# mLSTM normaliser updates: which PSUM bank holds them, and the VectorE ordering in the chunk step

A Trainium2 kernel in raw Bass, reviewed for correctness before it was run.

## The reference

~~~python
import math
import jax, jax.numpy as jnp
from jax import lax
import numpy as np
D_MODEL = 1024
BATCH = 1
SEQ = 1024
DEPTH = 1
M_HEADS = 4
M_QK_DIM = 128
M_V_DIM = 256
M_QK = M_HEADS * M_QK_DIM
M_WIDTH = M_HEADS * M_V_DIM
M_CHUNK = 64
CONV_WIDTH = 4
A_HEADS = 8
A_HEAD_DIM = 64
A_V_DIM = 2 * A_HEAD_DIM
A_QK = A_HEADS * 2 * A_HEAD_DIM
A_WIDTH = A_HEADS * A_V_DIM
Q_BLOCK = 128
ROPE_THETA = 500000.0
ROPE_DIMS = A_HEAD_DIM // 4
EPS = 1e-6
SPLIT_SIZES = (2 * M_QK, M_WIDTH, 4 * M_HEADS, M_WIDTH, M_WIDTH, A_QK, A_QK, A_WIDTH, A_WIDTH, 2 * D_MODEL)
IN_COLS = sum(SPLIT_SIZES)
kernel_name = "hybrid_mlstm_diffattn_gated_block"
def _rmsnorm(x, g):
    xf = x.astype(jnp.float32)
    y = xf * lax.rsqrt(jnp.mean(xf * xf, axis=-1, keepdims=True) + EPS)
    return (y * g.astype(jnp.float32)).astype(x.dtype)
def _rope_partial(x):
    S = x.shape[-2]
    half = ROPE_DIMS // 2
    inv = ROPE_THETA ** (-jnp.arange(0, ROPE_DIMS, 2, dtype=jnp.float32) / ROPE_DIMS)
    ang = jnp.arange(S, dtype=jnp.float32)[:, None] * inv[None, :]
    cos, sin = jnp.cos(ang), jnp.sin(ang)
    xf = x.astype(jnp.float32)
    x1, x2, rest = xf[..., :half], xf[..., half:ROPE_DIMS], xf[..., ROPE_DIMS:]
    out = jnp.concatenate([x1 * cos - x2 * sin, x2 * cos + x1 * sin, rest], axis=-1)
    return out.astype(x.dtype)
def _centred_dwconv(x, w, b):
    C = x.shape[-1]
    left = CONV_WIDTH // 2
    y = lax.conv_general_dilated(x, w[:, None, :].astype(x.dtype), window_strides=(1,),
                                 padding=[(left, CONV_WIDTH - 1 - left)],
                                 dimension_numbers=('NWC', 'WIO', 'NWC'), feature_group_count=C)
    return y + b.astype(x.dtype)
def _mlstm_chunkwise(q, k, v, i_pre, log_f):
    N, H, S, dk = q.shape
    dv = v.shape[-1]
    L = M_CHUNK
    nc = S // L
    f32 = jnp.float32
    q = q.astype(f32) * (dk ** -0.5)
    def chunk(t):
        return jnp.moveaxis(t.astype(f32).reshape(t.shape[:2] + (nc, L) + t.shape[3:]), 2, 0)
    qc, kc, vc, ic = chunk(q), chunk(k), chunk(v), chunk(i_pre)
    ac = jnp.cumsum(chunk(log_f), axis=-1)
    causal = jnp.tril(jnp.ones((L, L), dtype=bool))
    def body(carry, xs):
        C, n, m = carry
        qb, kb, vb, ib, ab = xs
        D = ab[..., :, None] - ab[..., None, :] + ib[..., None, :]
        D = jnp.where(causal, D, -jnp.inf)
        inter = ab + m[..., None]
        mj = jnp.maximum(inter, jnp.max(D, axis=-1))
        w_inter = jnp.exp(inter - mj)
        s = jnp.einsum('nhjd,nhsd->nhjs', qb, kb) * jnp.exp(D - mj[..., None])
        num = w_inter[..., None] * jnp.einsum('nhjd,nhde->nhje', qb, C) + jnp.einsum('nhjs,nhse->nhje', s, vb)
        den = w_inter * jnp.einsum('nhjd,nhd->nhj', qb, n) + jnp.sum(s, axis=-1)
        h = num / jnp.maximum(jnp.abs(den), jnp.exp(-mj))[..., None]
        A = ab[..., -1]
        g = A[..., None] - ab + ib
        m_new = jnp.maximum(A + m, jnp.max(g, axis=-1))
        wk = jnp.exp(g - m_new[..., None])
        decay = jnp.exp(A + m - m_new)
        C_new = decay[..., None, None] * C + jnp.einsum('nhs,nhsd,nhse->nhde', wk, kb, vb)
        n_new = decay[..., None] * n + jnp.einsum('nhs,nhsd->nhd', wk, kb)
        return (C_new, n_new, m_new), h
    init = (jnp.zeros((N, H, dk, dv), f32), jnp.zeros((N, H, dk), f32), jnp.zeros((N, H), f32))
    _, hs = lax.scan(body, init, (qc, kc, vc, ic, ac))
    return jnp.moveaxis(hs, 0, 2).reshape(N, H, S, dv)
def _diff_attention(q, k, v, lam):
    B, H, _, S, dh = q.shape
    nb = S // Q_BLOCK
    scale = dh ** -0.5
    qb = jnp.moveaxis(q.reshape(B, H, 2, nb, Q_BLOCK, dh), 3, 0)
    def block(qblk):
        s = jnp.einsum('bhcqd,bhckd->bhcqk', qblk, k).astype(jnp.float32) * scale
        p = jax.nn.softmax(s, axis=-1)
        a = p[:, :, 0] - lam * p[:, :, 1]
        return jnp.einsum('bhqk,bhke->bhqe', a, v.astype(jnp.float32))
    out = lax.map(block, qb)
    return jnp.moveaxis(out, 0, 2).reshape(B, H, S, 2 * dh).astype(v.dtype)
def _layer(x, layer_idx, pre_g, w_in, conv_w, conv_b, gate_b, m_norm_g, lambda_qk, a_norm_g,
           w_branch_m, w_branch_a, b_merge, w_out, post_g):
    B, S, _ = x.shape
    xn = _rmsnorm(x, pre_g)
    proj = xn @ w_in
    cuts = [int(c) for c in np.cumsum(SPLIT_SIZES)[:-1]]
    m_qk, m_v, m_g, m_o, m_z, a_q, a_k, a_v, a_z, g_merge = jnp.split(proj, cuts, axis=-1)
    m_qk = jax.nn.silu(_centred_dwconv(m_qk, conv_w, conv_b))
    mq, mk = jnp.split(m_qk, 2, axis=-1)
    mq = mq.reshape(B, S, M_HEADS, M_QK_DIM).transpose(0, 2, 1, 3)
    mk = mk.reshape(B, S, M_HEADS, M_QK_DIM).transpose(0, 2, 1, 3)
    mv = m_v.reshape(B, S, M_HEADS, M_V_DIM).transpose(0, 2, 1, 3)
    gates = (m_g.reshape(B, S, 4, M_HEADS) + gate_b).astype(jnp.float32).transpose(2, 0, 3, 1)
    i_fw, f_fw, i_bw, f_bw = gates[0], gates[1], gates[2], gates[3]
    q2 = jnp.concatenate([mq, jnp.flip(mq, 2)], axis=0)
    k2 = jnp.concatenate([mk, jnp.flip(mk, 2)], axis=0)
    v2 = jnp.concatenate([mv, jnp.flip(mv, 2)], axis=0)
    i2 = jnp.concatenate([i_fw, jnp.flip(i_bw, -1)], axis=0)
    lf2 = jax.nn.log_sigmoid(jnp.concatenate([f_fw, jnp.flip(f_bw, -1)], axis=0))
    h2 = _mlstm_chunkwise(q2, k2, v2, i2, lf2)
    h = h2[:B] + jnp.flip(h2[B:], 2)
    h = _rmsnorm(h.transpose(0, 2, 1, 3), m_norm_g.reshape(M_HEADS, M_V_DIM)).astype(x.dtype)
    h_a = jax.nn.sigmoid(m_o) * h.reshape(B, S, M_WIDTH) * jax.nn.silu(m_z)
    aq = _rope_partial(a_q.reshape(B, S, A_HEADS, 2, A_HEAD_DIM).transpose(0, 2, 3, 1, 4))
    ak = _rope_partial(a_k.reshape(B, S, A_HEADS, 2, A_HEAD_DIM).transpose(0, 2, 3, 1, 4))
    av = a_v.reshape(B, S, A_HEADS, A_V_DIM).transpose(0, 2, 1, 3)
    lam_init = 0.8 - 0.6 * math.exp(-0.3 * layer_idx)
    lq = lambda_qk.astype(jnp.float32)
    lam = jnp.exp(jnp.sum(lq[0] * lq[1])) - jnp.exp(jnp.sum(lq[2] * lq[3])) + lam_init
    o = _diff_attention(aq, ak, av, lam)
    o = _rmsnorm(o, a_norm_g).astype(jnp.float32) * (1.0 - lam_init)
    o = o.astype(x.dtype).transpose(0, 2, 1, 3).reshape(B, S, A_WIDTH)
    h_b = o * jax.nn.silu(a_z)
    g = jax.nn.sigmoid(g_merge + b_merge)
    g_a, g_b = jnp.split(g, 2, axis=-1)
    y = g_a * (h_a @ w_branch_m) + g_b * (h_b @ w_branch_a)
    out = y @ w_out
    return x + _rmsnorm(out, post_g)
def setup_inputs(seed: int = 0) -> dict:
    key = jax.random.key(seed)
    ks = jax.random.split(key, 16)
    f32 = jnp.float32
    nrm = lambda k, shp, s: (jax.random.normal(k, shp, f32) * s)
    x = nrm(ks[0], (BATCH, SEQ, D_MODEL), 1.0)
    pre_norm_g = 1.0 + nrm(ks[1], (DEPTH, D_MODEL), 0.02)
    w_in = nrm(ks[2], (DEPTH, D_MODEL, IN_COLS), D_MODEL ** -0.5)
    conv_w = nrm(ks[3], (DEPTH, CONV_WIDTH, 2 * M_QK), CONV_WIDTH ** -0.5)
    conv_b = nrm(ks[4], (DEPTH, 2 * M_QK), 0.02)
    f_base = jnp.linspace(3.0, 6.0, M_HEADS, dtype=f32)
    zero = jnp.zeros((M_HEADS,), f32)
    gate_base = jnp.stack([zero, f_base, zero, f_base])[None]
    gate_b = gate_base + nrm(ks[5], (DEPTH, 4, M_HEADS), 0.1)
    m_norm_g = 1.0 + nrm(ks[6], (DEPTH, M_WIDTH), 0.02)
    lambda_qk = nrm(ks[7], (DEPTH, 4, A_HEAD_DIM), 0.1)
    a_norm_g = 1.0 + nrm(ks[8], (DEPTH, A_V_DIM), 0.02)
    w_branch_m = nrm(ks[9], (DEPTH, M_WIDTH, D_MODEL), M_WIDTH ** -0.5)
    w_branch_a = nrm(ks[10], (DEPTH, A_WIDTH, D_MODEL), A_WIDTH ** -0.5)
    b_merge = nrm(ks[11], (DEPTH, 2 * D_MODEL), 0.02)
    w_out = nrm(ks[12], (DEPTH, D_MODEL, D_MODEL), D_MODEL ** -0.5)
    post_norm_g = 1.0 + nrm(ks[13], (DEPTH, D_MODEL), 0.02)
    return {"x": x, "pre_norm_g": pre_norm_g, "w_in": w_in, "conv_w": conv_w, "conv_b": conv_b,
            "gate_b": gate_b, "m_norm_g": m_norm_g, "lambda_qk": lambda_qk, "a_norm_g": a_norm_g,
            "w_branch_m": w_branch_m, "w_branch_a": w_branch_a, "b_merge": b_merge, "w_out": w_out,
            "post_norm_g": post_norm_g}
def reference(x, pre_norm_g, w_in, conv_w, conv_b, gate_b, m_norm_g, lambda_qk, a_norm_g,
              w_branch_m, w_branch_a, b_merge, w_out, post_norm_g):
    for l in range(DEPTH):
        x = _layer(x, l, pre_norm_g[l], w_in[l], conv_w[l], conv_b[l], gate_b[l], m_norm_g[l],
                   lambda_qk[l], a_norm_g[l], w_branch_m[l], w_branch_a[l], b_merge[l], w_out[l],
                   post_norm_g[l])
    return x
_drawn_inputs = setup_inputs
def setup_inputs(seed=0):
    import zlib
    import numpy as np
    out = dict(_drawn_inputs(seed))
    spreads = {}
    factors = {'conv_b': 7.969, 'm_norm_g': 7.125, 'a_norm_g': 4.69, 'b_merge': 8.0, 'post_norm_g': 3.88}
    for name, (base, spread) in spreads.items():
        noise = np.random.default_rng([zlib.crc32(name.encode()), seed]).standard_normal(out[name].shape)
        drawn = base * np.exp(spread * noise) if base else spread * noise
        out[name] = __import__('jax').numpy.asarray(drawn.astype(out[name].dtype))
    for name, factor in factors.items():
        out[name] = (out[name] * factor).astype(out[name].dtype)
    return out
~~~

## The kernel before

This version failed with a data race:

~~~text
PsumBankConflict: PSUM bank conflict (core 0): DVE READ(ps) and the earlier PE WRITE(ps) both use PSUM bank 7, partitions 0-31, and nothing orders them: the earlier instruction is PE instruction #638 and engine DVE is only synchronized with PE instructions through #632. Two engines may not access one 2048-byte PSUM bank within the same 32-partition quadrant at the same time, reads included and whether or not their bytes overlap (here partitions 0-127 on PE and 0-127 on DVE): the bank is one single-ported RAM per partition and the hardware does not arbitrate. On trn2 the NEFF runs to completion and NRT reports TRAINIUM_NC_ERROR_TYPE_PSUM_COLLISION (NRT_EXEC_COMPLETED_WITH_ERR, code 1004), a colliding read can return corrupted data and a colliding Activation or DVE write is mostly dropped; measured for every pairing of a PE write, an Activation read or write and a DVE read or write in one block, clean across quadrants and across banks. Order the two with a semaphore wait, or put them on different banks. (neuron-cc's scheduler fences such pairs, in a pass concourse does not run; Tile serializes the accesses to each PSUM bank.)
Prior Instruction I-1759 :  PE Matmult out=[dt.float32@ps_set+3584:[[4096, 128], [1, 258]]] in=[dt.float32r@v_split_set+1806:[[4128, 128], [1, 258]], dt.float32r@pt_split_set+384:[[512, 128], [1, 128]]] start_tensor_calc=False stop_tensor_calc=True tile_size=(128, 128) tile_position=(0, 0)  update:S[intra_done]++1
[cut]
~~~

Parts that the change does not touch are left out, as marked.

~~~python
import math
from contextlib import ExitStack
import numpy as np
import concourse.bass as bass
from concourse import mybir
P = 128
D = 1024
S = 1024
KT = D // P
ST = S // P
HALF = 512
MH, MQK, MV = 4, 128, 256
NC = S // P
AH, AD, AV = 8, 64, 128
CONV = 4
THETA, ROPE = 500000.0, AD // 4
EPS = 1e-6
LAM_INIT = 0.8 - 0.6 * math.exp(-0.3 * 0)
MASKED = -1e30
LARGEST = 80.0
SPLITS = (2 * MH * MQK, MH * MV, 4 * MH, MH * MV, MH * MV, 2 * AH * AD, 2 * AH * AD, AH * AV, AH * AV, 2 * D)
C_MQK, C_MV, C_MG, C_MO, C_MZ, C_AQ, C_AK, C_AV, C_AZ, C_GM, IN_COLS = (
    int(c) for c in np.cumsum((0,) + SPLITS))
G_M = 8
G_A = G_M + 8 * MH
G_GL = G_A + 4 * (AH - 1)
G_G = G_GL + 4
G_FA = G_G + 8
G_FB = G_FA + KT
G_O = G_FB + KT
G_END = G_O + KT
F32 = mybir.dt.float32
F32R = mybir.dt.float32r
ALU = mybir.AluOpType
ACT = mybir.ActivationFunctionType
AX_X = mybir.AxisListType.X
PASSES = ((0, 0), (0, 1), (1, 0))
QUARTER = 2 * P
QUARTERS = D // QUARTER
AHEAD = 6
SPLIT_K = 2
K_ID, K_REV, K_MASK, K_COS, K_SIN = 0, P, 2 * P, 4 * P, 4 * P + S
K_END = 4 * P + 2 * S
Q_B, Q_WINTER, Q_EMJ, Q_WK = range(4)
Q_ALL = 4
ROWS = 32 + MH
V_CW, V_CB, V_MG = 0, CONV * 2 * MH, (CONV + 1) * 2 * MH
V_BM, V_AG, V_ROWS = V_MG + KT, V_MG + 3 * KT, V_MG + 3 * KT + 1
PREP_DVE = ("wg_zero", "wg_hi", "wg_lo", "vecs", "conv0", "again", "bmerge", "pick",
# ... lines 50 to 52 left out
PREP_ACT = ("lam_exp", "exp_f", "ln_f", "decay", "w_inter", "emj", "w_k")
N_SMALL = 13
# ... lines 55 to 64 left out
V_ROUND = (0, 3)
# ... lines 66 to 70 left out
def hybrid_block(nc, x, pre_norm_g, w_in, conv_w, conv_b, gate_b, m_norm_g, lambda_qk, a_norm_g,
                 w_branch_m, w_branch_a, b_merge, w_out, post_norm_g, consts, out):
    ctx = ExitStack()
    with ctx:
        def sb(name, shape, dt=F32, at=ctx):
            return at.enter_context(nc.sbuf_tensor(name, shape, dt))
        def sem(name):
            return ctx.enter_context(nc.semaphore(name))
        def signal(name, per_head=1, base=0):
            return Signal(sem(name), per_head, base)
        spill_m = nc.dram_tensor("spill_m", [KT, P, S], F32, kind="Internal").ap()
        spill_a = nc.dram_tensor("spill_a", [KT, P, S], F32, kind="Internal").ap()
        m_rows = nc.dram_tensor("m_rows", [2, MH, S], F32, kind="Internal").ap()
        spill_g = nc.dram_tensor("spill_g", [2 * KT, P, S], F32, kind="Internal").ap()
# ... lines 85 to 147 left out
        kT = sb("k_split", [P, 2, S], F32R, at=m_scope)
        kseq = sb("k_seq", [P, NC, P], at=m_scope)
        vS = sb("v_split", [P, 2, NC, MV + 2], F32R, at=m_scope)
        ab = sb("sigmoid_work", [P, 2, S], at=m_scope)
# ... lines 152 to 160 left out
        dsm = sb("den", [P, 3, 2], at=m_scope)
        hc = sb("head_cols", [P, 16, Q_ALL], at=m_scope)
        hd = sb("head_decay", [P, 16], at=m_scope)
        hg = sb("head_gain", [P, 2], at=m_scope)
# ... lines 165 to 201 left out
        ps = ctx.enter_context(nc.psum_tensor("ps", [P, 8, HALF], F32))
# ... lines 203 to 249 left out
        upd_done = signal("upd_done", 7)
        intersc_done = signal("intersc_done", 7)
        num_done = signal("num_done", 8)
        den_chain = signal("den_chain", 24)
# ... lines 254 to 307 left out
        def _(sp):
# ... lines 309 to 334 left out
            for dst, src in small:
                sp.dma_start(dst, src, allow_slow_non_contiguous=True).then_inc(small_loaded, 16)
            assert len(small) == N_SMALL
            load_weights(0, 0, 0, 0, w_in_v, C_MQK)
# ... lines 339 to 372 left out
            with sp.Fori(0, MH - 1) as h:
                m_head(h, False)
            m_head(MH - 1, True)
            def store_a(h, n):
                sp.wait_ge(a_ost.sem, a_ost.after(h, 2 * n + 1))
# ... lines 378 to 384 left out
            def a_tiles(h, first):
                for j, c in enumerate((C_AQ, C_AK, C_AV, C_AZ)):
# ... lines 387 to 389 left out
                    if not first:
                        store_a(h - 1, j)
            a_tiles(0, True)
            with sp.Fori(1, AH - 1) as h:
                a_tiles(h, False)
# ... lines 395 to 455 left out
        def _(pool):
            def split_weights(base, per_head, h, j):
                g, b = tile_no(base, per_head, h, j)
                if isinstance(g, int) and g < 2:
                    pool.wait_ge(raw_loaded[b], 16)
                    for k in range(0, KT, SPLIT_K):
                        ks_ = slice(k, k + SPLIT_K)
                        hi = pool.tensor_tensor(wsp[b][:, 0, ks_], raw[b][:, ks_],
                                                ones[:, 0:1].unsqueeze(2).to_broadcast([P, SPLIT_K, P]), ALU.mult)
                    hi.then_inc(w_first, 1)
                    pool.wait_ge(w_first, g + 1)
# ... lines 467 to 502 left out
            def w_arguments(h):
                pool.wait_ge(w_arg_loaded, 32 * h + 32)
                for r in range(2):
                    for c in range(0, NC, 2):
                        at = w_arg[:, r, c * P:(c + 2) * P].rearrange("p (c j) -> p c j", c=2)
                        w = pool.tensor_tensor(at, masks_f[:, r].unsqueeze(1).to_broadcast([P, 2, P]), at, ALU.subtract)
                w.then_inc(w_arg_set, 1)
            w_arguments(0)
# ... lines 511 to 527 left out
            def split_out(n, j):
# ... lines 529 to 535 left out
                for k in range(0, KT, SPLIT_K):
                    ks_ = slice(k, k + SPLIT_K)
                    hi = pool.tensor_tensor(wo[n % 2][:, 0, ks_, cols], raw[b][:, ks_],
                                            ones[:, 0:1].unsqueeze(2).to_broadcast([P, SPLIT_K, P]), ALU.mult)
                hi.then_inc(w_first, 1)
                pool.wait_ge(w_first, 2 + 2 * n + j + 1)
# ... lines 542 to 550 left out
        def _(pe):
            def proj_half(base, per_head, h, j, half, moving=xs, amid=None, amid_at=KT // 2, begin=0, end=KT):
# ... lines 553 to 564 left out
                if end == KT:
                    mm.then_inc(proj_done, 1)
            def product(dst, st, mv, start=True, stop=True):
                for n, (a, b) in enumerate(PASSES):
                    mm = pe.matmul(dst, st(a), mv(b), start=(start and n == 0), stop=(stop and n == 2))
# ... lines 570 to 585 left out
                                       start=(k == 0 and n == 0), stop=(k == KT - 1 and n == 2))
                return mm
            pe.wait_ge(first_loaded, 16 * 2)
            pe.wait_ge(consts_set, 2)
            for half in range(2):
                mm = pe.matmul(ps[:, 6 + half, :], ones[0:1, :], pre_row[:, half * HALF:(half + 1) * HALF],
                               start=True, stop=True)
            mm.then_inc(gain_done, 1)
            for t in range(ST // 2):
                x_transposes(t)
            pe.wait_ge(small_loaded, 16 * N_SMALL)
            pe.wait_ge(gain_set, 1)
            pe.transpose(ps[:, 7, 0:V_ROWS], vrows[:], ident[0:V_ROWS, 0:V_ROWS]).then_inc(prep_pe, 1)
            pe.wait_ge(x_lo, ST)
            pe.wait_ge(prep_dve, prep_dve_at("wg_lo"))
            gate_products(0, 0, KT // 2)
            x_transposes(4)
            gate_products(0, KT // 2, KT)
            x_transposes(5)
            proj_half(0, 0, 0, 0, 0, end=KT // 2)
            x_transposes(6)
            proj_half(0, 0, 0, 0, 0, begin=KT // 2)
            x_transposes(7)
            pe.wait_ge(x_lo, 2 * ST)
            pe.wait_ge(prep_dve, prep_dve_at("vecs"))
            gate_products(1, 0, KT).then_inc(prep_pe, 1)
            proj_half(0, 0, 0, 0, 1)
            for j in range(1, 6):
                proj_half(0, 0, 0, j, 0)
                proj_half(0, 0, 0, j, 1)
            pe.wait_ge(prep_act, prep_act_at("decay"))
            for m in range(MH):
                for r in range(2):
                    at = 256 + 2 * NC * m + NC * r
                    mm = pe.matmul(ps[:, 7, at:at + NC], pick[:, r, m, :], r_dec[:], start=True, stop=True)
            mm.then_inc(prep_pe, 1)
            pe.wait_ge(prep_act, prep_act_at("w_k"))
            for q, row in enumerate((r_i, r_winter, r_t, r_wk)):
                for c in range(NC):
                    mm = pe.transpose(ps[:, 2 + q, c * ROWS:(c + 1) * ROWS], row[:, c * P:(c + 1) * P],
                                      ident[0:ROWS, 0:ROWS])
            mm.then_inc(prep_pe, 1)
            for half in range(2):
                proj_half(0, 0, 0, 6, half)
            pe.wait_ge(prep_dve, prep_dve_at("decay_all"))
            pe.matmul(ps[:, 7, 0:NC * Q_ALL * MH], rev[:], colrev[:].rearrange("p c q m -> p (c q m)"),
                      start=True, stop=True).then_inc(prep_pe, 1)
            def tr_round(h, k, srcs, first=False):
                bank = (7, 2)[k % 2]
                if not first:
                    pe.wait_ge(tr_read.sem, tr_read.after(h, k) - 2)
                for q, src in enumerate(srcs):
                    mm = pe.transpose(ps[:, bank, q * P:(q + 1) * P], src, ident[:])
                mm.then_inc(tr_done.sem, 1)
            def k_rounds(h):
                pe.wait_ge(conv_dve.sem, conv_dve.after(h + 1, 11))
                for i in range(2):
                    tr_round(h, 6 + i, [qkf[:, 1, c * P:(c + 1) * P] for c in range(4 * i, 4 * i + 4)])
            def v_rounds(h, e, first=False):
                g, _ = tile_no(G_M, 8, h, 6 + e)
                pe.wait_ge(proj_read, 2 * g + 2)
                for i in range(2):
                    tr_round(h, 4 + 4 * e + i, [vz[:, e, c * P:(c + 1) * P] for c in range(4 * i, 4 * i + 4)], first)
            def chunk(r, t):
                return t if r == 0 else NC - 1 - t
            def m_scores(h, t):
                if t == 0:
                    pe.wait_ge(qk_lo.sem, qk_lo.after(h, 1))
                    pe.wait_ge(tr_read.sem, tr_read.after(h - 1, 9))
                else:
                    pe.wait_ge(score_kept.sem, score_kept.after(h, t - 1))
                for r in range(2):
                    c = chunk(r, t)
                    sl = slice(c * P, (c + 1) * P)
                    mm = product(ps[:, 2, r * P:(r + 1) * P], lambda a: kT[:, a, sl], lambda b: qT[:, b, sl])
                mm.then_inc(score_done.sem, 1)
            def n_updates(h):
                pe.wait_ge(hcols.sem, hcols.after(h, 0))
                for c in range(NC):
                    at = MV + 4 + 2 * c
                    pe.matmul(ps[:, 7, at:at + 2], kseq[:, c], hc[:, c:16 - c:15 - 2 * c, Q_WK], start=True, stop=True)
            def m_products(h, t):
                if t > 0:
                    pe.wait_ge(clo_done.sem, clo_done.after(h, t - 1))
                    pe.wait_ge(num_done.sem, num_done.after(h, t - 1))
                    for r in range(2):
                        c = chunk(r, t)
                        sl = slice(c * P, (c + 1) * P)
                        mm = product(ps[:, (5, 3)[r], 0:MV + 2], lambda a: qT[:, a, sl], lambda b: cs[:, b, r, :])
                    mm.then_inc(inter_done.sem, 1)
                if t < NC - 1:
                    pe.wait_ge(kwlo_done.sem, kwlo_done.after(h, t))
                    if t > 0:
                        pe.wait_ge(state_done.sem, state_done.after(h, t - 1))
                    for r in range(2):
                        c = chunk(r, t)
                        mm = product(ps[:, 6, r * MV:(r + 1) * MV], lambda a: kw[:, a, r, :],
                                     lambda b: vS[:, b, c, 0:MV])
                    mm.then_inc(upd_done.sem, 1)
                pe.wait_ge(ptlo_done.sem, ptlo_done.after(h, t))
                for r in range(2):
                    c = chunk(r, t)
                    mm = product(ps[:, (4, 7)[r], 0:MV + 2], lambda a: pt[:, a, r, :], lambda b: vS[:, b, c, :])
                mm.then_inc(intra_done.sem, 1)
            def h_rounds(h, e):
                for i in range(2):
                    tr_round(h, 2 * e + i, [hacc[:, c, e * P:(e + 1) * P] for c in range(4 * i, 4 * i + 4)],
                             first=(e == 0))
            def m_head(h, last):
                proj_half(G_M, 8, h, 0, 0, amid=lambda: v_rounds(h - 1, 1))
                m_scores(h, 0)
                n_updates(h)
                for t in range(NC):
                    proj_half(G_M, 8, h, (t + 1) // 2, (t + 1) % 2)
                    m_products(h, t)
                    if t + 1 < NC // 2:
                        m_scores(h, t + 1)
                proj_half(G_M, 8, h, 4, 1)
                proj_half(G_M, 8, h, 5, 0)
                pe.wait_ge(num_done.sem, num_done.after(h, NC - 1))
                pe.wait_ge(hs_done.sem, hs_done.after(h))
                h_rounds(h, 0)
                proj_half(G_M, 8, h, 5, 1)
                h_rounds(h, 1)
                for half in range(2):
                    proj_half(G_M, 8, h, 6, half)
                proj_half(G_M, 8, h, 7, 0, amid=None if last else lambda: v_rounds(h, 0), amid_at=5)
                proj_half(G_M, 8, h, 7, 1, amid=None if last else lambda: k_rounds(h), amid_at=7)
            pe.wait_ge(prep_dve, prep_dve_at("col_bw"))
            proj_half(0, 0, 0, 7, 0, amid=lambda: v_rounds(-1, 0, first=True))
            proj_half(0, 0, 0, 7, 1, amid=lambda: k_rounds(-1))
            with pe.Fori(0, MH - 1) as h:
                m_head(h, False)
            m_head(MH - 1, True)
            def a_scores(h, q):
                if q == 0:
                    pe.wait_ge(k_doubled, 32 * h + 32)
                    pe.wait_ge(a_qk_lo.sem, a_qk_lo.after(h, 3))
                for c in range(2):
                    if q > 0:
                        pe.wait_ge(a_exp.sem, a_exp.after(h, 2 * (q - 1) + c))
                    elif not is_zero(h):
                        pe.wait_ge(a_exp.sem, a_exp.after(h, c) - 2)
                    for i in range(2):
                        for b in range(2):
                            mm = pe.matmul(ps[:, 2 + 2 * c + i, :], qs[:, c, q * P:(q + 1) * P],
                                           ks[:, c, b, i * HALF:(i + 1) * HALF], start=(b == 0), stop=(b == 1))
                    mm.then_inc(a_score.sem, 1)
            def a_round(h, k, srcs, first=False):
                if not first:
                    pe.wait_ge(a_tr_read.sem, a_tr_read.after(h, k) - 1)
                for n, src in enumerate(srcs):
                    mm = pe.transpose(ps[:, 6, n * P:(n + 1) * P], src, ident[:])
                mm.then_inc(a_tr.sem, 1)
            def mix_round(h, q, i):
                if i == 0:
                    pe.wait_ge(a_mix.sem, a_mix.after(h, 4 * q + 3))
                a_round(h, round_of(q, i), [am[q % 2][:, k * P:(k + 1) * P] for k in range(4 * i, 4 * i + 4)])
            def pv(h, n):
                pe.wait_ge(a_tr_read.sem, a_tr_read.after(h, round_of(2 * n + 1, 1)))
                if n > 0:
# ... lines 747 to 753 left out
            def squares(h, n):
                pe.wait_ge(a_osq.sem, a_osq.after(h, n))
                pe.matmul(ps[:, 7, 2 * P:4 * P], ones[:], osq[:], start=True, stop=True).then_inc(a_ss.sem, 1)
            def a_head(h, first, last):
                def filler(n, amid=None, begin=0, end=KT):
# ... lines 759 to 772 left out
                for q in range(ST):
# ... lines 774 to 790 left out
                    if q % 2 == 1:
                        pv(h, q // 2)
            a_head(0, True, False)
            with pe.Fori(1, AH - 1) as h:
                a_head(h, False, False)
            a_head(AH - 1, False, True)
            squares(AH - 1, 3)
            with pe.Fori(0, 4) as c:
# ... lines 799 to 833 left out
        def _(dve):
# ... lines 835 to 842 left out
            mark(dve.tensor_scalar(wgs[:].rearrange("p i k c -> p (i k c)"),
                                   ones[:, 0:1].to_broadcast([P, 2 * KT * P]), 0.0, None, ALU.mult), "wg_zero")
            def x_low(t):
                for i in range(2):
# ... lines 847 to 887 left out
            mark(dve.tensor_copy(pick[:], ident[0:ROWS, 0:64].rearrange("p (r x) -> p r x", r=2)[:, :, 0:MH].unsqueeze(3)
                                 .to_broadcast([ROWS, 2, MH, P])), "pick")
            lam2 = lamb[:].rearrange("p (j two) d -> p j two d", two=2)
            mark(dve.tensor_tensor(lamt[:], lam2[:, :, 0], lam2[:, :, 1], ALU.mult), "lam_products")
# ... lines 892 to 952 left out
            a_end, m_end = chunks(r_t)[:, :, P - 1], chunks(r_m)[:, :, P - 1]
            mark(dve.tensor_tensor(r_mp[:, 1:NC], a_end[:, 0:NC - 1], m_end[:, 0:NC - 1], ALU.add), "m_prev")
            after_step("m_prev")
            mark(dve.tensor_tensor(r_dec[:], r_mp[:], m_end, ALU.subtract), "decay")
            wide = [ROWS, NC, P]
            mark(dve.tensor_tensor(chunks(r_winter), r_mp[:].unsqueeze(2).to_broadcast(wide), chunks(r_m),
                                   ALU.subtract), "w_inter")
            mark(dve.tensor_tensor(r_t[:], r_t[:], r_m[:], ALU.add), "a_plus_m")
            mark(dve.tensor_tensor(chunks(r_wk), chunks(r_i), m_end.unsqueeze(2).to_broadcast(wide),
                                   ALU.subtract), "w_k")
            mark(dve.tensor_copy(r_reset[32:32 + MH], r_m[32:32 + MH, ::-1]), "m_rev")
            conv_taps(0, 0)
            dve.wait_ge(x_tr, 2 * ST)
            clear_pads()
            conv_taps(0, 1)
            dve.wait_ge(prep_act, prep_act_at("lam_exp"))
            mark(dve.scalar_tensor_tensor(neglam[:], lams[:, 3:4], -LAM_INIT, lams[:, 2:3], ALU.add,
                                          ALU.subtract), "neglam")
            conv_final(0, 0)
            dve.wait_ge(prep_pe, 4)
            cols_ps = ps[:, 2:2 + Q_ALL, 0:NC * ROWS].rearrange("p q (c x) -> p c q x", x=ROWS)
            mark(dve.tensor_copy(col[:, 0:NC], cols_ps[:, :, :, 0:MH]), "col_fw")
            mark(dve.tensor_copy(colrev[:], cols_ps[:, :, :, 32:ROWS]), "col_rev")
            mark(dve.tensor_copy(decay[:], ps[:, 7, 256:256 + 16 * MH].rearrange("p (m c) -> p m c", m=MH)), "decay_all")
            dve.wait_ge(prep_pe, 5)
            mark(dve.tensor_copy(col[:, NC:2 * NC], ps[:, 7, 0:NC * Q_ALL * MH].rearrange(
                "p (c q m) -> p c q m", c=NC, q=Q_ALL)), "col_bw")
            after_step("col_bw")
            v_low(0, 0)
            ones_cols = ones[:, 0:2 * NC].rearrange("p (c two) -> p c two", two=2)
            dve.tensor_copy(vS[:, 0, :, MV:MV + 2], ones_cols)
            dve.tensor_scalar(vS[:, 1, :, MV:MV + 2], ones_cols, 0.0, None, ALU.mult)
            conv_final(0, 1)
            qk_low(0, 0)
            qk_low(0, 1)
            v_low(0, 1)
            def gate_clamp(h, e, part):
                g, _ = tile_no(G_M, 8, h, 2 * e + part)
                dve.wait_ge(proj_read, 2 * g + 2)
                src = rawb[:] if part == 0 else zg[:, e]
                if part == 0 and e == 1:
                    dve.wait_ge(gate_dve.sem, gate_dve.after(h, 2))
                dve.tensor_scalar(ab[:, part], src, -1.0, LARGEST, ALU.mult, ALU.min).then_inc(gate_dve.sem, 1)
            def gate_sum(h, e):
                dve.wait_ge(gate_act.sem, gate_act.after(h, 5 * e + 3))
                dve.tensor_tensor(ab[:, 1], ab[:, 0], ab[:, 1], ALU.add).then_inc(gate_dve.sem, 1)
            def gate_final(h, e):
                dve.wait_ge(gate_act.sem, gate_act.after(h, 5 * e + 4))
                dve.scalar_tensor_tensor(zg[:, e], zg[:, e], hg[:, e:e + 1], ab[:, 1], ALU.mult,
                                         ALU.mult).then_inc(gate_dve.sem, 1)
            def chunk(r, t):
                return t if r == 0 else NC - 1 - t
            def m_step(h, t):
                dve.wait_ge(w_done.sem, w_done.after(h, t))
                if t < NC // 2:
                    dve.wait_ge(score_done.sem, score_done.after(h, t))
                    scores = ps[:, 2, 0:2 * P].rearrange("p (r j) -> p r j", r=2)
                else:
                    dve.wait_ge(score_kept.sem, score_kept.after(h, NC - 1 - t))
                    scores = sc[:, NC - 1 - t, ::-1]
                dve.tensor_tensor(wt[:], scores, wt[:], ALU.mult).then_inc(ptf_done.sem, 1)
                if t < NC - 1:
                    dve.wait_ge(kwhi_done.sem, kwhi_done.after(h, t))
                    for r in range(2):
                        lo = dve.scalar_tensor_tensor(kw[:, 1, r], kseq[:, chunk(r, t)], hc[:, 8 * r + t, Q_WK:Q_WK + 1],
                                                      kw[:, 0, r].bitcast(F32), ALU.mult, ALU.subtract)
                    lo.then_inc(kwlo_done.sem, 1)
                dve.wait_ge(pthi_done.sem, pthi_done.after(h, t))
                dve.tensor_tensor(pt[:, 1], wt[:], pt[:, 0].bitcast(F32), ALU.subtract).then_inc(ptlo_done.sem, 1)
                if t == 1:
                    clear_pads()
                if t == 2:
                    gate_clamp(h, 0, 0)
                elif t == 4:
                    gate_clamp(h, 0, 1)
                elif t == 5:
                    gate_sum(h, 0)
                elif t == 6:
                    gate_final(h, 0)
                    gate_clamp(h, 1, 0)
                def add_intra(r):
                    src = ps[:, (4, 7)[r], 0:MV + 2]
                    if t > 0:
                        return dve.tensor_tensor(num[:, r], src, num[:, r], ALU.add)
                    return dve.tensor_copy(num[:, r], src)
                if t < NC - 1:
                    dve.wait_ge(upd_done.sem, upd_done.after(h, t))
                    upd = ps[:, 6, :].rearrange("p (r e) -> p r e", r=2)
                    def nup(r):
                        at = MV + 4 + 2 * chunk(r, t) + r
                        return ps[:, 7, at:at + 1].to_broadcast([P, 2])
                    if t == 0:
                        dve.tensor_copy(cf[:, :, 0:MV], upd)
                        for r in range(2):
                            d = dve.tensor_copy(cf[:, r, MV:MV + 2], nup(r))
                    else:
                        dve.wait_ge(clo_done.sem, clo_done.after(h, t - 1))
                        for r in range(2):
                            dve.scalar_tensor_tensor(cf[:, r, 0:MV], cf[:, r, 0:MV], hd[:, 8 * r + t:8 * r + t + 1],
                                                     upd[:, r], ALU.mult, ALU.add)
                            d = dve.scalar_tensor_tensor(cf[:, r, MV:MV + 2], cf[:, r, MV:MV + 2],
                                                         hd[:, 8 * r + t:8 * r + t + 1], nup(r), ALU.mult, ALU.add)
                    d.then_inc(state_done.sem, 1)
                if t > 0:
                    dve.wait_ge(intersc_done.sem, intersc_done.after(h, t - 1))
                dve.wait_ge(intra_done.sem, intra_done.after(h, t))
                add_intra(0)
                add_intra(1).then_inc(num_done.sem, 1)
                dve.wait_ge(num_done.sem, num_done.after(h, t))
                dve.tensor_scalar(dsm[:, 0], num[:, :, MV], -1.0, None, ALU.mult).then_inc(den_chain.sem, 1)
                dve.wait_ge(den_chain.sem, den_chain.after(h, 3 * t))
                for r in range(2):
                    d = dve.scalar_tensor_tensor(dsm[:, 1, r:r + 1], num[:, r, MV:MV + 1],
                                                 hc[:, 8 * r + t, Q_EMJ:Q_EMJ + 1], dsm[:, 0, r:r + 1],
                                                 ALU.max, ALU.max)
                d.then_inc(den_chain.sem, 1)
                dve.wait_ge(den_chain.sem, den_chain.after(h, 3 * t + 1))
                dve.reciprocal(dsm[:, 2], dsm[:, 1]).then_inc(den_chain.sem, 1)
                if t < NC - 1:
                    dve.wait_ge(chi_done.sem, chi_done.after(h, t))
                    dve.tensor_tensor(cs[:, 1], cf[:], cs[:, 0].bitcast(F32), ALU.subtract).then_inc(clo_done.sem, 1)
                dve.wait_ge(den_chain.sem, den_chain.after(h, 3 * t + 2))
                if t > 0:
                    dve.wait_ge(h_done.sem, h_done.after(h, t - 1))
                for r in range(2):
                    c = chunk(r, t)
                    if t < NC // 2:
                        d = dve.tensor_scalar(hacc[:, c], num[:, r, 0:MV], dsm[:, 2, r:r + 1], None, ALU.mult)
                    else:
                        d = dve.scalar_tensor_tensor(hacc[:, c], num[:, r, 0:MV], dsm[:, 2, r:r + 1], hacc[:, c],
                                                     ALU.mult, ALU.add)
                d.then_inc(h_done.sem, 1)
            def h_out(h, e):
                for k in (2 * e, 2 * e + 1):
                    i = k % 2
                    dve.wait_ge(tr_done.sem, tr_done.after(h, k))
                    dve.wait_ge(spilled_m[i], 16 * (2 * h + (e + 1)))
                    dve.tensor_tensor(hst[:, i], ps[:, (7, 2)[i], :], zg[:, e, i * HALF:(i + 1) * HALF],
                                      ALU.mult).then_inc(tr_read.sem, 1)
            def shuffle(hh, n):
                swap = [(i + ROPE // 2) % ROPE if i < ROPE else i for i in range(32)]
                for half in range(2):
                    cols = slice(half * HALF, (half + 1) * HALF)
                    if is_zero(hh):
                        g, _ = tile_no(G_M, 8, MH - 1, 4 + n // 2)
                    else:
                        g, _ = tile_no(G_A, 4, hh - 1, n // 2)
                    dve.wait_ge(proj_read, 2 * g + half + 1)
                    dve.sem_inc(step_begun, 1)
                    dve.stream_shuffle((rawa, rawb)[n // 2][:, cols], qkf[:, n // 2, cols], swap).then_inc(shuf_done, 1)
            own = (slice(0, AD), slice(AD, P))
            def rope_first_k():
                dve.wait_ge(shuf_done, 4)
                dve.wait_ge(rope_loaded, 16 * 2)
                dve.tensor_tensor(qkf[:, 1], qkf[:, 1], cos, ALU.mult).then_inc(rope_k0, 1)
                dve.tensor_tensor(rawb[:], rawb[:], sin, ALU.mult).then_inc(rope_k0, 1)
                dve.wait_ge(rope_k0, 2)
                dve.tensor_tensor(qkf[:, 1], qkf[:, 1], rawb[:], ALU.add).then_inc(rope_k0, 1)
            def k_low(hh, comps=(0, 1)):
                for c in comps:
                    dve.wait_ge(a_qk_hi.sem, a_qk_hi.after(hh, c))
                    dve.tensor_tensor(ks[own[c], c, 1], qkf[own[c], 1], ks[own[c], c, 0].bitcast(F32),
                                      ALU.subtract).then_inc(a_qk_lo.sem, 1)
            def q_low(hh, c):
                dve.wait_ge(a_qk_hi.sem, a_qk_hi.after(hh, 2 + c))
                dve.tensor_tensor(qs[own[1 - c], c], qkf[own[c], 0], qs[own[c], c].bitcast(F32),
                                  ALU.subtract).then_inc(a_qk_lo.sem, 1)
            def m_head(h, last):
                dve.tensor_copy(hc[:], col[:, :, :, bass.ds(h, 1)].rearrange("p c q one -> p c (q one)")) \
                    .then_inc(hcols.sem, 1)
                dve.tensor_copy(hd[:], decay[:, bass.ds(h, 1), :].rearrange("p one c -> p (one c)")).then_inc(hcols.sem, 1)
                dve.tensor_copy(hg[:], vecs[:, bass.ds(V_MG + 2 * h, 2)]).then_inc(hcols.sem, 1)
                nxt = (h + 1) if not last else 0
                dve.tensor_copy(hcv[:], conv_cols[:, :, :, bass.ds(nxt, 1)].rearrange("p q w one -> p q (w one)")) \
                    .then_inc(hcols.sem, 1)
                for t in range(NC):
                    m_step(h, t)
                gate_clamp(h, 1, 1)
                dve.wait_ge(hs_act.sem, hs_act.after(h, 2))
                for c in range(NC):
                    d = dve.tensor_scalar(hacc[:, c], hacc[:, c], hstat[:, 1, c:c + 1], None, ALU.mult)
                d.then_inc(hs_done.sem, 1)
                gate_sum(h, 1)
                gate_final(h, 1)
                h_out(h, 0)
# ... lines 1138 to 1156 left out
            with dve.Fori(0, MH - 1) as h:
                m_head(h, False)
            m_head(MH - 1, True)
            def mix(h, q):
                b = q % 2
# ... lines 1162 to 1171 left out
            def maxima(h, q):
                for c in range(2):
                    dve.wait_ge(a_score.sem, a_score.after(h, 2 * q + c))
                    dve.tensor_reduce(nmax[:, q % 2, c:c + 1], ps[:, 2 + 2 * c:4 + 2 * c, :].rearrange("p b k -> p (b k)"),
                                      AX_X, ALU.max, negate=True).then_inc(a_max.sem, 1)
            def a_low_round(h, k, dst):
                dve.wait_ge(a_tr_hi.sem, a_tr_hi.after(h, k))
# ... lines 1179 to 1194 left out
            def a_head(h, first, last):
# ... lines 1196 to 1200 left out
                for q in range(ST):
# ... lines 1202 to 1228 left out
                    if q % 2 == 1:
                        o_square(h, q // 2)
            a_head(0, True, False)
            with dve.Fori(1, AH - 1) as h:
                a_head(h, False, False)
            a_head(AH - 1, False, True)
            o_out_gate(AH - 1, 3)
            def h_low(n, k):
# ... lines 1237 to 1307 left out
        def _(act):
# ... lines 1309 to 1363 left out
            def k_rows(h):
                for i in range(2):
                    act.wait_ge(tr_done.sem, tr_done.after(h, 6 + i))
                    act.activation(kseq[:, 4 * i:4 * i + 4], ps[:, (7, 2)[i], :].rearrange("p (c d) -> p c d", c=4),
                                   ACT.Copy).then_inc(tr_read.sem, 1)
            def v_high(h, e):
# ... lines 1370 to 1443 left out
            def m_step(h, t, last):
# ... lines 1445 to 1449 left out
                for r in range(2):
                    c = chunk(r, t)
                    a = act.activation(wt[:, r], w_arg[:, r, c * P:(c + 1) * P], ACT.Exp,
                                       bias=hc[:, 8 * r + t, Q_B:Q_B + 1])
                a.then_inc(w_done.sem, 1)
                if t < NC - 1:
# ... lines 1456 to 1459 left out
                    for r in range(2):
                        a = act.activation(kw[:, 0, r], kseq[:, chunk(r, t)], ACT.Copy,
                                           scale=hc[:, 8 * r + t, Q_WK:Q_WK + 1])
                    a.then_inc(kwhi_done.sem, 1)
                act.wait_ge(ptf_done.sem, ptf_done.after(h, t))
# ... lines 1465 to 1482 left out
                if t > 0:
                    act.wait_ge(inter_done.sem, inter_done.after(h, t - 1))
                    act.wait_ge(h_done.sem, h_done.after(h, t - 1))
                    for r in range(2):
                        a = act.activation(num[:, r], ps[:, (5, 3)[r], 0:MV + 2], ACT.Copy,
                                           scale=hc[:, 8 * r + t, Q_WINTER:Q_WINTER + 1])
                    a.then_inc(intersc_done.sem, 1)
                if t < NC - 1:
                    act.wait_ge(state_done.sem, state_done.after(h, t))
# ... lines 1492 to 1508 left out
            def m_head(h, last):
# ... lines 1510 to 1514 left out
                act.wait_ge(h_done.sem, h_done.after(h, NC - 1))
                junk = kseq[:].rearrange("p c d -> p (c d)").bitcast(mybir.dt.bfloat16)
                for c in range(NC):
                    a = act.activation(junk[:, c * MV:(c + 1) * MV], hacc[:, c], ACT.Square,
# ... lines 1519 to 1558 left out
            with act.Fori(0, MH - 1) as h:
                m_head(h, False)
            m_head(MH - 1, True)
            def exps(h, q, comps=(0, 1)):
                b = q % 2
# ... lines 1564 to 1637 left out
            for i in range(2):
                act.wait_ge(spilled_m[i], 16 + 16 * 2 * MH)
            a_head(0, True, False)
            with act.Fori(1, AH - 1) as h:
                a_head(h, False, False)
            a_head(AH - 1, False, True)
            o_rstd(AH - 1, 3)
            def h_high(n, k):
# ... lines 1646 to 1706 left out
_INS = ["x", "pre_norm_g", "w_in", "conv_w", "conv_b", "gate_b", "m_norm_g", "lambda_qk", "a_norm_g",
# ... lines 1708 to 1725 left out
def kernel(**inputs):
# ... lines 1727 to 1731 left out
    args = [nc.dram_tensor(n, a.shape, mybir.dt.from_np(a.dtype), kind="ExternalInput").ap()
            for n, a in arrays.items()]
    out = nc.dram_tensor("out", (1, S, D), F32, kind="ExternalOutput").ap()
# ... lines 1735 to 1738 left out
~~~

## The change

The eight small matmuls of `n_updates` compute every chunk's increment of the mLSTM normaliser once per head, and VectorE folds one column per direction into `cf` at each step. The change keeps these columns in bank 3, beside the second direction's inter-chunk product, so that VectorE can read them while TensorE writes the intra-chunk product into bank 7. VectorE now waits for `intersc_done` before the state update, so ScalarE has finished with bank 3 when VectorE reads it.

~~~diff
--- before.py
+++ after.py
@@ -662,9 +662,9 @@
             def n_updates(h):
                 pe.wait_ge(hcols.sem, hcols.after(h, 0))
                 for c in range(NC):
                     at = MV + 4 + 2 * c
-                    pe.matmul(ps[:, 7, at:at + 2], kseq[:, c], hc[:, c:16 - c:15 - 2 * c, Q_WK], start=True, stop=True)
+                    pe.matmul(ps[:, 3, at:at + 2], kseq[:, c], hc[:, c:16 - c:15 - 2 * c, Q_WK], start=True, stop=True)
             def m_products(h, t):
                 if t > 0:
                     pe.wait_ge(clo_done.sem, clo_done.after(h, t - 1))
                     pe.wait_ge(num_done.sem, num_done.after(h, t - 1))
@@ -1029,8 +1029,10 @@
                     gate_sum(h, 0)
                 elif t == 6:
                     gate_final(h, 0)
                     gate_clamp(h, 1, 0)
+                if t > 0:
+                    dve.wait_ge(intersc_done.sem, intersc_done.after(h, t - 1))
                 def add_intra(r):
                     src = ps[:, (4, 7)[r], 0:MV + 2]
                     if t > 0:
                         return dve.tensor_tensor(num[:, r], src, num[:, r], ALU.add)
@@ -1039,9 +1041,9 @@
                     dve.wait_ge(upd_done.sem, upd_done.after(h, t))
                     upd = ps[:, 6, :].rearrange("p (r e) -> p r e", r=2)
                     def nup(r):
                         at = MV + 4 + 2 * chunk(r, t) + r
-                        return ps[:, 7, at:at + 1].to_broadcast([P, 2])
+                        return ps[:, 3, at:at + 1].to_broadcast([P, 2])
                     if t == 0:
                         dve.tensor_copy(cf[:, :, 0:MV], upd)
                         for r in range(2):
                             d = dve.tensor_copy(cf[:, r, MV:MV + 2], nup(r))
@@ -1052,10 +1054,8 @@
                                                      upd[:, r], ALU.mult, ALU.add)
                             d = dve.scalar_tensor_tensor(cf[:, r, MV:MV + 2], cf[:, r, MV:MV + 2],
                                                          hd[:, 8 * r + t:8 * r + t + 1], nup(r), ALU.mult, ALU.add)
                     d.then_inc(state_done.sem, 1)
-                if t > 0:
-                    dve.wait_ge(intersc_done.sem, intersc_done.after(h, t - 1))
                 dve.wait_ge(intra_done.sem, intra_done.after(h, t))
                 add_intra(0)
                 add_intra(1).then_inc(num_done.sem, 1)
                 dve.wait_ge(num_done.sem, num_done.after(h, t))
~~~

## The check

The check is the build for the chip, then a run in the instruction-level simulator with its race detector on. The run must end, and the outputs must be finite and agree with the reference within bounds. The ways it can end:

A. it passes
B. a data race: two accesses to the same memory (SBUF, PSUM or DRAM) that nothing orders, a PSUM bank conflict among them
C. a semaphore race: a wait that different increments can meet, or an increment or clear that is not ordered with a wait and can change what the wait sees
D. deadlock or hang: instructions wait on each other for ever, whether the build finds the cycle, the simulator stops, or the run times out
E. NaN or inf turns up in an output or on the way
F. wrong values: finite, but they differ from the reference by more than the check allows
G. a read of memory that was never written or still holds another tile's data, or an access out of bounds
H. the build refuses the kernel: no space, an operand or instruction that the hardware rules do not allow, or a check of the builder such as low-precision accumulation
I. the chip stops the program with an error

## The review, before the run

**The old conflict.** `nup` read bank 7 after only `upd_done`, while TensorE could already write `ps[:, (4, 7)[r], 0:MV + 2]`. The reported gap, #632 to #638, is exactly the six intra matmuls of a step. With `nup` in bank 3, VectorE touches bank 7 within a step only in `add_intra(1)`, after `intra_done`.

**Bank 3, step 0.**
- `n_updates(h)` precedes upd(h,0) in TensorE's program order. VectorE reads after `dve.wait_ge(upd_done.sem, upd_done.after(h, t))`, so the write is covered.
- The next TensorE write to bank 3 is the inter product of step 1. It waits for `num_done.after(h, 0)`, which VectorE signals after its `nup` reads.
- ScalarE first reads bank 3 after that product, so it cannot meet the step-0 reads.

**Bank 3, steps 1 to 6.**
- TensorE writes inter r=1, ScalarE reads it into `num[:, r]` and signals `intersc_done` on the r=1 activation.
- VectorE now waits for `intersc_done.after(h, t - 1)` before `nup`. This orders it after the ScalarE read and, through `inter_done`, after the TensorE write.
- `upd_done.after(h, t)` also covers that write, because upd follows inter on TensorE.
- The next inter write waits for `num_done.after(h, t)`, behind both readers. At step 7 `nup` is not read.

**Head boundary.** `n_updates(h+1)` has no bank-3 wait of its own. TensorE has already passed `num_done.after(h, NC - 1)` before `h_rounds`. That signal lies behind VectorE's step-7 wait on `intersc_done`, hence behind ScalarE's last bank-3 read.

For head 0, VectorE reads `cols_ps` from banks 2 to 5 before "col_bw". TensorE waits for `prep_dve_at("col_bw")` before the heads begin. Attention scores reuse bank 3 only after the last head.

**Data kept in the bank.** The inter product fills columns 0 to 257 and the normaliser columns are 260 to 275. Each `start=True` clears the bank's written-bits. The Trainium skill's "PSUM — Partial Sum Buffer" says the data stays readable. Every `n_updates` group is one matmul, so nothing accumulates onto a cleared bit. Bank 6 already relies on this with two groups.

**Indices.** `hc[:, c:16 - c:15 - 2 * c, Q_WK]` selects entries c and 15−c. Backward step t=7−c is entry 8+7−c, so column `2 * chunk(r, t) + r` is correct for both directions.

**Deadlock from the earlier wait.** ScalarE performs the inter scaling before it waits for `state_done.after(h, t)`. Inter(t) needs only step t−1 signals. TensorE's upd(t+1) also waits for `state_done(t)`, but it comes after inter(t+1), which already needs `num_done(t)`. No new cycle appears. The wait still runs at step 7, since it sits outside the `t < NC - 1` block.

**Counts.** `intersc_done` keeps seven increments per head, and the same wait value is only moved earlier. `add_intra` still follows it, so the in-place use of `num` stays ordered.

**Other banks in the step.**
- Bank 4: intra(t+1) waits for `ptlo_done(t+1)`, after VectorE's reads of step t.
- Bank 6: upd(t+1) waits for `state_done(t)`, set on the last VectorE operation reading the bank.
- Bank 7: `m_scores(h, 0)` waits for `tr_read.after(h - 1, 9)`, and `h_rounds` follows `num_done(h, 7)`.
- Bank 2: the scores are held by `score_kept`. ScalarE's copy is in omitted lines after its `ptf_done` wait.

**Operands.** `kseq` and `hc` are reused only after signals that follow `n_updates`. `nup` is the only PSUM input of its VectorE instruction, and its shape is unchanged.

**Least trust.** Bank 3 now serves three engines, but every pair closes above. The remaining doubt is code beyond the earlier stop, which came at step 0 of the first head. One example is `tr_read`, incremented by VectorE for rounds 0–3 and by ScalarE for rounds 6 and 7; the full ordering is in omitted lines.

Chances: A 0.79, B 0.09, C 0.02, D 0.03, E 0.01, F 0.04, G 0.01, H 0.01, I 0.00.

Forecast: A

## The result

The version passed the check. It also gave the right result on a Trainium2 chip.

## Why

The failing run shows what had to be fixed. The prior write starts at `ps_set+3584`, and 3584 = 7 × 512, so it is bank 7. Its operand `v_split_set+1806` is chunk 7, since 7 × 258 = 1806. In direction 1 chunk 7 is step 0. The instruction increments `intra_done`, and #633 to #638 are six instructions, the number of matmuls in two three-pass products. The latest TensorE signal that VectorE had waited for was `upd_done` when `nup` read the same bank.

**Bank 7 now.** In `m_step`, VectorE reads bank 7 only in `add_intra(1)`, after `dve.wait_ge(intra_done.sem, intra_done.after(h, t))`. The pair that stopped the earlier run is gone.

**Bank 3, TensorE against VectorE.** `n_updates(h)` precedes the step-0 update products on TensorE, so `upd_done.after(h, t)` covers its writes. From step 1 the inter product of direction 1 also writes bank 3. It precedes the update product in `m_products`, so the same wait covers it. The next inter product waits for `num_done.after(h, t - 1)`, which VectorE signals after its `nup` reads.

**Bank 3, ScalarE against VectorE.** ScalarE reads `ps[:, (5, 3)[r], 0:MV + 2]`, and its last activation increments `intersc_done`. The moved line `dve.wait_ge(intersc_done.sem, intersc_done.after(h, t - 1))` now stands before the `nup` reads. With the wait left in its old place, `upd_done` would order VectorE after TensorE but not after ScalarE's read. Two reads of one bank by two engines also count as a conflict, as the tool text says ("reads included"). That variant was not run.

**The next head.** TensorE passes `num_done.after(h, NC - 1)` before `h_rounds`, hence before the next `n_updates`. On VectorE that signal follows the wait for step 7's scaling. The moved wait stands outside `if t < NC - 1:`, so step 7 still performs it. Inside that block, step 7 would have lost the order between ScalarE's write of `num` and `add_intra`.

**The values.** The inter product fills columns 0 to 257, and the normaliser columns start at `MV + 4` = 260 and end at 275. The Trainium skill's "PSUM — Partial Sum Buffer" says a first matmul clears written-bits over the bank, not data. Each normaliser column pair comes from a single matmul, so clearing its bits later loses nothing. A start column of `MV - 2` = 254 would have put chunk 1's pair in columns 256 and 257, where the step-1 inter product overwrites it before `nup` reads it; not run.

**No cycle.** In ScalarE's `m_step` the `intersc_done` increment comes first and `act.wait_ge(state_done.sem, state_done.after(h, t))` comes after it. VectorE waits for the former and then signals the latter. In the opposite ScalarE order, ScalarE would wait for `state_done` of step t while VectorE, before signalling it, waited for the scaling that ScalarE had not reached.

**Not settled.** No run isolates either half of the change, so the need for the moved wait rests on the code. The orders in omitted lines are known only through the pass. What the earlier wait costs in time is not shown.

## On a chip

A simulator pass covers only the orders its race detector tracks and its own model of PSUM, so it leaves open whether the chip's banks and written-bits behave alike. Here the chip run also gave the right result. The bank rule rests on the tool text, and the survival of data under cleared bits rests on the skill page "PSUM — Partial Sum Buffer".

## The review in hindsight

The forecast was right. The deciding step was treating bank 3 as shared by three engines and closing each pair. In particular it noted that the moved wait "orders it after the ScalarE read", and that the next inter write "waits for `num_done.after(h, t)`, behind both readers". It also checked that an earlier wait adds no cycle by placing the inter scaling before ScalarE's wait for `state_done`, and that columns 260 to 275 lie clear of the inter product.

One small claim was left unproved. It says the earlier stop "came at step 0 of the first head". Step 0 can be counted from the operand offset, 1806 = 7 × 258, but the review did not count it. Nothing in the forecast depended on it. The bank 6 line is also loose: `state_done` is set on a normaliser operation, which reads bank 3 and follows the last bank 6 read in VectorE's program order, so its conclusion still stands.

## What to carry to other kernels

When data moves to another PSUM bank to end a conflict, list again every engine that reads or writes the new bank, and find an ordering line for each pair, including two readers. A wait on TensorE's product does not order another engine's read of that product. When a wait is moved earlier, check that the engine it waits for signals before it waits in turn for something the moved wait now delays. Check also that the wait still runs on the last trip.
